# A change to a kernel

A Trainium2 kernel in Tile for eight cores. Each change is traced through the code before it is run; then its result is given, and at the end why.

## The inputs

From the reference program:

~~~python
D_MODEL = 1024
BATCH = 1
SEQ = 1024
DEPTH = 2
GRID_W = 64
CTX_LEN = 256
N_HEADS = 8
N_KV_HEADS = 2
HEAD_DIM = D_MODEL // N_HEADS
Q_PER_KV = N_HEADS // N_KV_HEADS
ROPE_THETA = 10000.0
Q_BLOCK = 128
CONV_WIDTH = D_MODEL // 2
CONV_TAPS = 3
SGU_WIDTH = D_MODEL // 2
SGU_GROUPS = 8
SGU_GROUP_DIM = SGU_WIDTH // SGU_GROUPS
CHUNK = 128
MIX_IN = 3 * CONV_WIDTH + 2 * SGU_WIDTH
MIX_OUT = CONV_WIDTH + SGU_WIDTH
FFN_HIDDEN = -(-8 * D_MODEL // (3 * 256)) * 256
ALPHA = (2.0 * DEPTH) ** 0.25
BETA = (8.0 * DEPTH) ** -0.25
N_EVEN = (DEPTH + 1) // 2
N_ODD = DEPTH // 2
LN_EPS = 1e-5
RMS_EPS = 1e-6
kernel_name = "hybrid_conv_sgu_gqa_prefix_deepnorm"
_drawn_inputs = setup_float32
def setup_float32(seed: int = 0) -> dict:
    key = jax.random.key(0)
    ks = jax.random.split(key, 21)
    f32 = jnp.float32
    nrm = lambda k, shape, s: jax.random.normal(k, shape, f32) * s
    D = D_MODEL
    return {
        "x": nrm(ks[0], (BATCH, SEQ, D), 1.0),
        "c": nrm(ks[1], (BATCH, D), 1.0),
        "ctx": nrm(ks[2], (BATCH, CTX_LEN, D), 1.0),
        "c_ctx": nrm(ks[3], (D,), 1.0),
        "ada_w": nrm(ks[4], (DEPTH, D, 6 * D), 0.5 * D ** -0.5),
        "ada_b": nrm(ks[5], (DEPTH, 6 * D), 0.01),
        "ln_g": 1.0 + nrm(ks[6], (DEPTH, 2, D), 0.05),
        "ln_b": nrm(ks[7], (DEPTH, 2, D), 0.01),
        "ffn_w_in": nrm(ks[8], (DEPTH, D, 2 * FFN_HIDDEN), D ** -0.5),
        "ffn_w_out": nrm(ks[9], (DEPTH, FFN_HIDDEN, D), BETA * FFN_HIDDEN ** -0.5),
        "mix_w_in": nrm(ks[10], (N_EVEN, D, MIX_IN), D ** -0.5),
        "conv_w": nrm(ks[11], (N_EVEN, CONV_TAPS, CONV_WIDTH), CONV_TAPS ** -0.5),
        "sgu_ln_g": 1.0 + nrm(ks[12], (N_EVEN, SGU_WIDTH), 0.05),
        "sgu_ln_b": nrm(ks[13], (N_EVEN, SGU_WIDTH), 0.01),
        "sgu_w": nrm(ks[14], (N_EVEN, SGU_GROUPS, CHUNK, CHUNK), CHUNK ** -0.5),
        "sgu_b": 1.0 + nrm(ks[15], (N_EVEN, SGU_GROUPS, CHUNK), 0.01),
        "mix_w_out": nrm(ks[16], (N_EVEN, MIX_OUT, D), BETA * MIX_OUT ** -0.5),
        "attn_w_qkv": nrm(ks[17], (N_ODD, D, (N_HEADS + 2 * N_KV_HEADS) * HEAD_DIM), D ** -0.5),
        "q_norm_g": 1.0 + nrm(ks[18], (N_ODD, HEAD_DIM), 0.05),
        "k_norm_g": 1.0 + nrm(ks[19], (N_ODD, HEAD_DIM), 0.05),
        "attn_w_out": nrm(ks[20], (N_ODD, N_HEADS * HEAD_DIM, D), BETA * (N_HEADS * HEAD_DIM) ** -0.5),
    }
def setup_float32(seed=0):
    import zlib
    import numpy as np
    out = dict(_drawn_inputs(seed))
    spreads = {}
    factors = {'ctx': 8.0,
     'c_ctx': 8.0,
     'ada_b': 8.0,
     'ln_b': 2.796,
     'sgu_ln_g': 8.0,
     'sgu_ln_b': 8.0,
     'sgu_b': 8.0,
     'q_norm_g': 8.0,
     'k_norm_g': 8.0}
    for name, (base, spread) in spreads.items():
        noise = np.random.default_rng([zlib.crc32(name.encode()), seed]).standard_normal(out[name].shape)
        drawn = base * np.exp(spread * noise) if base else spread * noise
        out[name] = __import__('jax').numpy.asarray(drawn.astype(out[name].dtype))
    for name, factor in factors.items():
        out[name] = (out[name] * factor).astype(out[name].dtype)
    return out
def setup_inputs():
    return {k: jnp.asarray(v).astype(jnp.bfloat16) for k, v in setup_float32(0).items()}
~~~

## The kernel

This version passes the check below. Parts that the changes do not touch are left out, as marked.

~~~python
import numpy as np
import ml_dtypes
from concourse import mybir, bass
from concourse.libnrt import PhysicalAddress, logical_to_physical_core_id
DBG = False
BF = mybir.dt.bfloat16
F32 = mybir.dt.float32
I32 = mybir.dt.int32
ALU = mybir.AluOpType
ACTF = mybir.ActivationFunctionType
AX = mybir.AxisListType
ALPHA = (2.0 * 2) ** 0.25
H2 = ALPHA / 2
EPS_LN = 1e-5
EPS_RMS = 1e-6
D = 1024
HID = 1408
NM = 11
SAME_DIE = [True] * 4 + [False] * 4
def input_shard_spec():
    return {
        "ffn_w_out": (None, "hbm", None),
        "attn_w_out": (None, "hbm", None),
        "sgu_w": (None, "hbm", None, None),
        "sgu_b": (None, "hbm", None),
        "conv_w": (None, None, "hbm"),
        "sgu_ln_g": (None, "hbm"),
        "sgu_ln_b": (None, "hbm"),
    }
# ... lines 30 to 43 left out
def kernel(tc, ins, outs):
    nc = tc.nc
    out = outs[0]
    V, A, G, T = nc.vector, nc.scalar, nc.gpsimd, nc.tensor
# ... lines 48 to 67 left out
    def dump(name, ap):
        if DBG:
            d = nc.dram_tensor("dbg_" + name, list(ap.shape), ap.dtype)
            nc.sync.dma_start(out=d[tuple(slice(None) for _ in ap.shape)], in_=ap)
    from contextlib import ExitStack
    with ExitStack() as es:
        cp = es.enter_context(tc.sbuf_pool(name="cp", bufs=1))
        wp = es.enter_context(tc.sbuf_pool(name="wp", bufs=1))
        ap_ = es.enter_context(tc.sbuf_pool(name="acts", bufs=1))
        tp = es.enter_context(tc.sbuf_pool(name="tmp", bufs=2))
        psa = es.enter_context(tc.psum_pool(name="psa", bufs=3))
        pb_stack = ExitStack()
        pstate = {"b": pb_stack.enter_context(tc.psum_pool(name="psb0", bufs=5)), "n": 0}
        def psum(shape, dt=F32, name="ps"):
            if pstate["b"] is None:
                return psa.tile(shape, dt, name=name, tag="ps")
            pstate["n"] += 1
            pool = psa if (pstate["n"] * 3) % 8 < 3 else pstate["b"]
            return pool.tile(shape, dt, name=name, tag="ps")
        SYNC = mybir.DependencyInfo(mybir.DependencyClass.Sync, mybir.DependencyReason.DATA)
        bulk = []
        def wload(dst, src, after=None, depth=3):
            d = nc.sync.dma_start(out=dst, in_=src)
            if len(bulk) >= depth:
                tc.add_manual_dep(d.ins, bulk[-depth].ins.name, SYNC, reason="pace bulk loads")
            if after is not None:
                tc.add_manual_dep(d.ins, after.ins.name, SYNC, reason="hold a load back")
            bulk.append(d)
        cvec = cp.tile([128, 2, 8], BF, name="cvec")
        nc.scalar.dma_start(out=cvec[:, 0, :], in_=ins["c"][0, :].rearrange("(p k) -> p k", k=8))
        nc.scalar.dma_start(out=cvec[:, 1, :], in_=ins["c_ctx"][:].rearrange("(p k) -> p k", k=8))
        idn = cp.tile([128, 128], BF, name="idn")
        nc.scalar.dma_start(out=idn[:], in_=idn_d[:, :])
        warm = cp.tile([128, 1], F32, name="warm")
        V.memset(warm[:], 0.0)
        A.activation(out=warm[:], in_=warm[:], func=ACTF.Silu)
        adaw = [wp.tile([128, 8, 256], BF, name="adaw0", tag="ada0"),
                wp.tile([128, 8, 512], BF, name="adaw1", tag="ada1"),
                None]
        atag = ["ada0", "ada1", "wB"]
        acols = [(0, 0, 256), (0, 2048, 512), (1, 0, 768)]
        adab = [cp.tile([1, 256], BF, name="adab0"), cp.tile([1, 512], BF, name="adab1"), cp.tile([1, 768], BF, name="adab2")]
        def load_ada(i, parts):
            l, c0, n = acols[i]
            if adaw[i] is None:
                adaw[i] = wp.tile([128, 8, n], BF, name=f"adaw{i}", tag=atag[i])
            src = ins["ada_w"][l, :, bass.ds(pid * n + c0, n)].rearrange("(p k) n -> p k n", k=8)
            for q in range(parts):
                k0, k1 = q * 8 // parts, (q + 1) * 8 // parts
                wload(adaw[i][:, k0:k1, :], src[:, k0:k1, :])
            nc.sync.dma_start(out=adab[i][:], in_=ins["ada_b"][l:l + 1, bass.ds(pid * n + c0, n)])
        load_ada(0, 2)
        big = ap_.tile([128, 4 * D], BF, name="big")
        xt = big[:].rearrange("p (a d) -> p a d", a=4)
        nc.sync.dma_start(out=xt[:, 0:2, :], in_=ins["x"][0, bass.ds(g * 256, 256), :].rearrange("(a p) d -> p a d", p=128))
        nc.sync.dma_start(out=xt[0:64, 2, :], in_=ins["ctx"][0, bass.ds(g * 64, 64), :])
        nc.sync.dma_start(out=xt[64:128, 2, :], in_=ins["ctx"][0, bass.ds(go * 64, 64), :])
        mw = ins["mix_w_in"]
        wv = wp.tile([128, 8, 512], BF, name="wv", tag="wA")
        wmix = wp.tile([128, 4, 8, 256], BF, name="wmix", tag="wB")
        wload(wv[:, :, 0:256], mw[0, :, bass.ds(j * 256 + 2048, 256)].rearrange("(k p) n -> p k n", p=128), depth=8)
        sT = cp.tile([128, 2, 8], BF, name="sT")
        A.activation(out=sT[:], in_=cvec[:], func=ACTF.Silu)
        nc.sync.dma_start(out=xt[0:1, 3, :], in_=ins["x"][0, bass.ds(((g * 256 + 1023) & 1023).with_bounds(min_val=0, max_val=1023), 1), :])
        nc.sync.dma_start(out=xt[1:2, 3, :], in_=ins["x"][0, bass.ds(((g * 256 + 256) & 1023).with_bounds(min_val=0, max_val=1023), 1), :])
        nc.sync.dma_start(out=xt[2:3, 3, :], in_=ins["ctx"][0, bass.ds(((g * 64 + 255) & 255).with_bounds(min_val=0, max_val=255), 1), :])
        nc.sync.dma_start(out=xt[3:4, 3, :], in_=ins["ctx"][0, bass.ds(((g * 64 + 64) & 255).with_bounds(min_val=0, max_val=255), 1), :])
        vecs = cp.tile([72, 128], BF, name="vecs")
        sw = cp.tile([128, 4, 128], BF, name="sw")
        swc = cp.tile([64, 4, 128], BF, name="swc")
        sb = cp.tile([1, 4, 128], BF, name="sb")
        sbc = cp.tile([1, 4, 64], BF, name="sbc")
        sgb = cp.tile([128, 2, 256], BF, name="sgb")
        mask = cp.tile([128, 4], F32, name="mask")
        perm = cp.tile([128, 128], BF, name="perm")
        rope = cp.tile([128, 2, 256], BF, name="rope")
        def small(dst, src):
            nc.sync.dma_start(out=dst, in_=src)
        def small_loads1():
            small(vecs[0:32, :], ins["ln_g"][:, :, :].rearrange("l i (k p) -> (l i k) p", p=128))
            small(vecs[32:64, :], ins["ln_b"][:, :, :].rearrange("l i (k p) -> (l i k) p", p=128))
            small(vecs[64:70, :], ins["conv_w"][0, :, :].rearrange("t (m p) -> (t m) p", p=128))
            small(vecs[70:71, :], ins["q_norm_g"][0:1, :])
            small(vecs[71:72, :], ins["k_norm_g"][0:1, :])
        def small_loads2():
            small(sgb[:, 0, :], ins["sgu_ln_g"][0, :].partition_broadcast(128))
            small(sgb[:, 1, :], ins["sgu_ln_b"][0, :].partition_broadcast(128))
            small(mask[:], mask_d[bass.ds(pid * 128, 128), :])
            small(sw[:], ins["sgu_w"][0].rearrange("g p q -> p g q"))
            small(sb[:], ins["sgu_b"][0:1, :, :])
            small(swc[:, :, 0:64], ins["sgu_w"][0, :, bass.ds(hf * 64, 64), bass.ds(hf * 64, 64)].rearrange("g p q -> p g q"))
            small(swc[:, :, 64:128], ins["sgu_w"][0, :, bass.ds(hf * 64, 64), bass.ds(hfo * 64, 64)].rearrange("g p q -> p g q"))
            small(sbc[:], ins["sgu_b"][0:1, :, bass.ds(hf * 64, 64)])
        wmo = wp.tile([128, 4, D], BF, name="wmo", tag="wC")
        CG = [(0, 4), (4, 4), (8, 3)]
        def load_ffn_in(l, ci, after=None):
            m0, n = CG[ci]
            w = wp.tile([128, 2, 8, n * 128], BF, name=f"fin{l}_{ci}", tag=f"fin{ci}")
            for gu in range(2):
                src = ins["ffn_w_in"][l, :, bass.ds(j * HID + gu * 2 * HID + m0 * 128, n * 128)].rearrange("(k p) n -> p k n", p=128)
                for k0 in (0, 4):
                    wload(w[:, gu, k0:k0 + 4, :], src[:, k0:k0 + 4, :], after=after)
            return w
        def load_ffn_out(l, after=None):
            wo = []
            for ci, (k0, n) in enumerate(((0, 6), (6, 5))):
                w = wp.tile([128, n, D], BF, name=f"fout{l}_{ci}", tag=f"fout{ci}")
                for q in range(0, n, 2):
                    q1 = min(q + 2, n)
                    wload(w[:, q:q1, :], ins["ffn_w_out"][l, (k0 + q) * 128:(k0 + q1) * 128, :].rearrange("(k p) n -> p k n", p=128), after=after)
                wo.append(w)
            return wo
        ones = cp.tile([128, 128], BF, name="ones")
        G.memset(ones[:], 1.0)
        onef = cp.tile([128, 128], BF, name="onef")
        G.memset(onef[:], 1.0)
        epsr = cp.tile([128, 1], F32, name="epsr")
        G.memset(epsr[:], EPS_RMS)
        lsc = cp.tile([128, 1], F32, name="lsc")
        G.memset(lsc[:], float(-0.5 * np.log(128.0)))
        TS = [128, 192]
        rcv = [[ap_.tile([128, 8, TS[s]], BF, name=f"rcv{b}_{s}") for s in range(2)] for b in range(2)] * 2
        mrow = [cp.tile([16, 2 * n], BF, name=f"mrow{i}") for i, (_, _, n) in enumerate(acols)]
        kl = ap_.tile([128, 4, 256], BF, name="kl")
        kc = ap_.tile([128, 4, 64], BF, name="kc")
        vl = ap_.tile([128, 4, 2, 128], BF, name="vl")
        vc = ap_.tile([128, 2, 128], BF, name="vc")
        fin = ap_.tile([128, 8, D], BF, name="fin", tag="fin")
# ... lines 196 to 198 left out
        with tc.collective(replica_groups=[list(range(8))], shared_outs=shared, sems=22) as cc:
            S = list(cc.sems)
            gath_sem, kv_sem, fin_sem = S[0:3], S[3], S[4:6]
            ex_sem = S[6:22]
            mods = [cp.tile([128, 48, 2], F32, name=f"mods{l}") for l in range(2)]
            def ada_send(i):
                l, c0, n = acols[i]
                mine = cp.tile([2, 2, n], BF, name=f"mine{i}", tag="mine")
                for h0 in range(0, n, 512):
                    w = min(512, n - h0)
                    p = psum([2, w], name="adaps")
                    for k in range(8):
                        T.matmul(out=p[:], lhsT=sT[:, :, k], rhs=adaw[i][:, k, h0:h0 + w], start=(k == 0), stop=False)
                    T.matmul(out=p[:], lhsT=ones[0:1, 0:2], rhs=adab[i][:, h0:h0 + w], start=False, stop=True)
                    last = V.tensor_copy(out=mine[:, 0, h0:h0 + w], in_=p[:])
                    V.tensor_tensor(out=mine[:, 1, h0:h0 + w], in0=p[:], in1=mine[:, 0, h0:h0 + w], op=ALU.subtract)
                cc.remote_dma_broadcast_einops(mrow[i][:], mine[:].rearrange("p a n -> p (a n)"), remote_sem=gath_sem[i], repeat="R p f -> S (R p) f")
                cc.wait_inc(gath_sem[i], 16, acquire=[mrow[i][:]])
                return last
            def ada_recv(i):
                l, c0, n = acols[i]
                nt = n // 128
                t0 = c0 // 128
                p = psum([128, nt, 8, 2], name="modps")
                for t in range(nt):
                    pt = p[:, t].rearrange("p r k -> p (r k)")
                    T.matmul(out=pt, lhsT=mrow[i][:, t * 128:(t + 1) * 128], rhs=idn[0:16, 0:16], start=True, stop=False)
                    T.matmul(out=pt, lhsT=mrow[i][:, n + t * 128:n + (t + 1) * 128], rhs=idn[0:16, 0:16], start=False, stop=True)
                V.tensor_copy(out=mods[l][:, t0:t0 + 8 * nt, :].rearrange("p (r t) k -> p t r k", t=nt), in_=p[:])
# ... lines 228 to 241 left out
            XW = 388
            xT = finf[:, 0:8 * XW].rearrange("p (k t) -> p k t", k=8)
            hT = finf[:, 8 * XW:16 * XW].rearrange("p (k t) -> p k t", k=8)
            for a in range(4):
                p = psum([128, 8, 128], BF, name="xps")
                w = 4 if a == 3 else 128
                for k in range(8):
                    T.transpose(out=p[:, k, 0:w], in_=xt[0:w, a, k * 128:(k + 1) * 128], identity=idn[0:w, 0:w])
                if a < 2:
                    (A.copy if a else V.tensor_copy)(out=xT[:, :, 1 + a * 128:129 + a * 128], in_=p[:])
                elif a == 2:
                    V.tensor_copy(out=xT[:, :, 259:323], in_=p[:, :, 0:64])
                    A.copy(out=xT[:, :, 324:388], in_=p[:, :, 64:128])
                else:
                    V.tensor_copy(out=xT[:, :, 0:1], in_=p[:, :, 0:1])
                    V.tensor_copy(out=xT[:, :, 257:259], in_=p[:, :, 1:3])
                    V.tensor_copy(out=xT[:, :, 323:324], in_=p[:, :, 3:4])
            ada_recv(0)
            sc1 = cp.tile([128, 8, 2], F32, name="sc1")
            V.tensor_scalar(out=sc1[:], in0=mods[0][:, 8:16, :], scalar1=1.0, scalar2=None, op0=ALU.add)
            for k in range(8):
                V.tensor_scalar(out=hT[:, k, 0:258], in0=xT[:, k, 0:258], scalar1=sc1[:, k, 0:1], scalar2=mods[0][:, k, 0:1], op0=ALU.mult, op1=ALU.add)
            for k in range(8):
                if k < 4:
                    V.tensor_scalar(out=hT[:, k, 258:388], in0=xT[:, k, 258:388], scalar1=sc1[:, k, 1:2], scalar2=mods[0][:, k, 1:2], op0=ALU.mult, op1=ALU.add)
                else:
                    A.activation(out=hT[:, k, 258:388], in_=xT[:, k, 258:388], func=ACTF.Identity, scale=sc1[:, k, 1:2], bias=mods[0][:, k, 1:2])
            ax = [ap_.tile([128, 8, TS[s]], BF, name=f"ax{s}", tag=f"axn{s}") for s in range(2)]
            G.tensor_scalar(out=ax[0][:], in0=xT[:, :, 1:129], scalar1=H2, scalar2=None, op0=ALU.mult)
            G.tensor_scalar(out=ax[1][:, :, 0:128], in0=xT[:, :, 129:257], scalar1=H2, scalar2=None, op0=ALU.mult)
            G.tensor_scalar(out=ax[1][:, :, 128:192], in0=xT[:, :, 259:323], scalar1=H2, scalar2=None, op0=ALU.mult)
            dump("hT", hT)
            pv = psum([128, 72], BF, name="vecps")
            T.transpose(out=pv[:], in_=vecs[:], identity=idn[0:72, 0:72])
            vecT = cp.tile([128, 72], F32, name="vecT")
            V.tensor_copy(out=vecT[:], in_=pv[:])
            lng = lambda l, i: vecT[:, (l * 2 + i) * 8:(l * 2 + i) * 8 + 8]
            lnb = lambda l, i: vecT[:, 32 + (l * 2 + i) * 8:32 + (l * 2 + i) * 8 + 8]
            cw = lambda t, m: vecT[:, 64 + 2 * t + m:65 + 2 * t + m]
            qg, kg = vecT[:, 70:71], vecT[:, 71:72]
            ga = cp.tile([128, 32], F32, name="ga")
            ba = cp.tile([128, 32], F32, name="ba")
            G.tensor_scalar(out=ga[:], in0=vecT[:, 0:32], scalar1=H2, scalar2=None, op0=ALU.mult)
            G.tensor_scalar(out=ba[:], in0=vecT[:, 32:64], scalar1=H2, scalar2=None, op0=ALU.mult)
            swT = cp.tile([128, 4, 128], BF, name="swT")
            p = psum([128, 4, 128], BF, name="swps")
            for i in range(4):
                T.transpose(out=p[:, i, :], in_=sw[:, i, :], identity=idn[:])
            V.tensor_copy(out=swT[:], in_=p[:])
            swcT = cp.tile([128, 4, 64], BF, name="swcT")
            p = psum([128, 4, 64], BF, name="swps2")
            for i in range(4):
                T.transpose(out=p[:, i, :], in_=swc[:, i, :], identity=idn[0:64, 0:64])
            V.tensor_copy(out=swcT[:], in_=p[:])
            def vtile(k, a):
                if a < 2:
                    return hT[:, k, 1 + a * 128:129 + a * 128]
                return vcx[:, k, :]
            vcx = finf[:, 16 * XW:16 * XW + 1024].rearrange("p (k t) -> p k t", k=8)
            G.tensor_copy(out=vcx[:, :, 0:64], in_=hT[:, :, 259:323])
            G.tensor_copy(out=vcx[:, :, 64:128], in_=hT[:, :, 324:388])
            vst = cp.tile([128, 3, 6], F32, name="vst")
            vmv = cp.tile([128, 3, 2], F32, name="vmv")
            vg = [ap_.tile([128, 512], F32, name=f"vg{a}", tag=t) for a, t in enumerate(("h0", "h1", "snd0"))]
            for a in range(3):
                p = psum([128, 512], name="vps")
                for k in range(8):
                    T.matmul(out=p[:], lhsT=vtile(k, a), rhs=wv[:, k, :], start=(k == 0), stop=(k == 7))
                A.activation(out=vg[a][:], in_=p[:], func=ACTF.Gelu)
                V.bn_stats(out=vst[:, a, :], in_=vg[a][:])
                V.bn_aggr(out=vmv[:, a, :], in_=vst[:, a, :])
            def rsqrt_small(y, v, n, nm):
                hv_ = tp.tile([128, n], F32, name=nm + "h", tag="rs_h")
                t_ = tp.tile([128, n], F32, name=nm + "t", tag="rs_t")
                V.tensor_scalar(out=y.bitcast(I32), in0=v.bitcast(I32), scalar1=-0.5, scalar2=1597463007.0, op0=ALU.mult, op1=ALU.add)
                V.tensor_scalar(out=hv_[:], in0=v, scalar1=-0.5, scalar2=None, op0=ALU.mult)
                for _ in range(2):
                    for i in range(n):
                        V.scalar_tensor_tensor(out=t_[:, i:i + 1], in0=y[:, i:i + 1], scalar=hv_[:, i:i + 1], in1=y[:, i:i + 1], op0=ALU.mult, op1=ALU.mult)
                    V.scalar_tensor_tensor(out=y, in0=t_[:], scalar=1.5, in1=y, op0=ALU.add, op1=ALU.mult)
            vve = cp.tile([128, 3], F32, name="vve")
            vrs = cp.tile([128, 3], F32, name="vrs")
            V.tensor_scalar(out=vve[:], in0=vmv[:, :, 1], scalar1=EPS_LN, scalar2=None, op0=ALU.add)
            rsqrt_small(vrs[:], vve[:], 3, "vr")
            vn = finf[:, 16 * XW + 1024:16 * XW + 1792].rearrange("p (k t) -> p k t", k=3)
            for a in range(3):
                V.tensor_scalar(out=vg[a][:, 0:256], in0=vg[a][:, 0:256], scalar1=vmv[:, a, 0:1], scalar2=vrs[:, a:a + 1], op0=ALU.subtract, op1=ALU.mult)
                V.tensor_tensor(out=vg[a][:, 0:256], in0=vg[a][:, 0:256], in1=sgb[:, 0, :], op=ALU.mult)
                V.tensor_tensor(out=vn[:, a, :], in0=vg[a][:, 0:256], in1=sgb[:, 1, :], op=ALU.add)
            dump("vn", vn)
            NW = 324
            zc = finf[:, 0:648].rearrange("p (k t) -> p k t", k=2)
            ym = [finf[:, 1296:1808].rearrange("p (k t) -> p k t", k=4), finf[:, 1808:2576].rearrange("p (k t) -> p k t", k=4)]
            def proj(w, m, n0, n1):
                p = psum([128, n1 - n0], name="mxps")
                for k in range(8):
                    T.matmul(out=p[:], lhsT=wmix[:, w, k, m * 128:(m + 1) * 128], rhs=hT[:, k, n0:n1], start=(k == 0), stop=(k == 7))
                return p
            halo = [[(0, 0)], [(1, 257), (2, 258), (3, 323)]]
            crange = [(0, 130), (128, 324)]
            segs = [[(1, 0, 128)], [(129, 0, 128), (259, 128, 64)]]
            ug = [finf[:, 648:1292].rearrange("p (k t) -> p k t", k=2), None]
            def gate_conv(s):
                n0, n1 = crange[s]
                w = n1 - n0
                for m in range(2):
                    pc = proj(0, m, n0, n1)
                    gcs = tp.tile([128, w], BF, name="gcs", tag="w1k", bufs=5)
                    A.copy(out=gcs[:], in_=pc[:])
                    ph = proj(1, m, n0, n1)
                    z = tp.tile([128, w], BF, name="zc", tag="w1k", bufs=5)
                    V.tensor_tensor(out=z[:], in0=gcs[:], in1=ph[:], op=ALU.mult)
                    for i, c in halo[s]:
                        V.tensor_scalar(out=z[:, c - n0:c - n0 + 1], in0=z[:, c - n0:c - n0 + 1], scalar1=mask[:, i:i + 1], scalar2=None, op0=ALU.mult)
                    c1 = tp.tile([128, w - 2], BF, name="c1", tag="w1k", bufs=5)
                    cv = zc[:, m, n0:n0 + w - 2]
                    V.tensor_scalar(out=c1[:], in0=z[:, 0:w - 2], scalar1=cw(0, m), scalar2=None, op0=ALU.mult)
                    V.scalar_tensor_tensor(out=cv, in0=z[:, 1:w - 1], scalar=cw(1, m), in1=c1[:], op0=ALU.mult, op1=ALU.add)
                    V.scalar_tensor_tensor(out=cv, in0=z[:, 2:w], scalar=cw(2, m), in1=cv, op0=ALU.mult, op1=ALU.add)
            def gate_out(s):
                n0, n1 = crange[s]
                for m in range(2):
                    pb = proj(2, m, n0 + 1, n1 - 1)
                    for c, d, w in segs[s]:
                        V.tensor_tensor(out=ym[s][:, m, d:d + w], in0=zc[:, m, c - 1:c - 1 + w], in1=pb[:, c - n0 - 1:c - n0 - 1 + w], op=ALU.mult)
                for m in range(2):
                    pu = proj(3, m, n0 + 1, n1 - 1)
                    A.activation(out=ug[0][:, m, n0:n1 - 2], in_=pu[:], func=ACTF.Gelu)
            def spatial(s):
                for m in range(2):
                    p = psum([128, 256], name="sps")
                    T.matmul(out=p[:], lhsT=vn[:, s, m * 128:(m + 1) * 128], rhs=swT[:, 2 * m:2 * m + 2, :].rearrange("p a q -> p (a q)"), start=True, stop=False)
                    T.matmul(out=p[:], lhsT=ones[0:1, :], rhs=sb[:, 2 * m:2 * m + 2, :].rearrange("p a q -> p (a q)"), start=False, stop=True)
                    c = 129 * s if s else 1
# ... lines 376 to 378 left out
                    if s == 0:
                        continue
                    p = psum([128, 128], name="spc")
                    T.matmul(out=p[:], lhsT=vn[:, 2, m * 128:(m + 1) * 128], rhs=swcT[:, 2 * m:2 * m + 2, :].rearrange("p a q -> p (a q)"), start=True, stop=False)
                    T.matmul(out=p[:], lhsT=ones[0:1, :], rhs=sbc[:, 2 * m:2 * m + 2, :].rearrange("p a q -> p (a q)"), start=False, stop=True)
                    for hh in range(2):
                        q0, q1 = hh * 64, hh * 64 + 64
                        V.tensor_tensor(out=ym[1][q0:q1, 2 + m, 128:192], in0=ug[0][q0:q1, m, 258:322], in1=p[q0:q1, hh * 64:hh * 64 + 64], op=ALU.mult)
            def parts_of(l, s):
                if s == 0 or l == 1:
                    return [(0, 0, 128)]
                return [(0, 0, 128), (1, 128, 192)]
            nex = [0]
            PIECES = ((0, 6), (6, 8))
            def rview(b, s, tw):
                flat = rcv[b][s][:].rearrange("p k t -> p (k t)")
                return flat[:, 0:8 * tw].rearrange("p (k t) -> p k t", k=8)
            def out_proj(b, s, l, lhs, nk, rhs, axs, gate):
                parts = parts_of(l, s)
                tw = parts[-1][2]
                snd = ap_.tile([128, 8, tw], BF, name=f"snd{b}_{s}", tag=f"snd{s}")
                for m0, m1 in PIECES:
                    for m2 in range(m0, m1, 2):
                        p = psum([128, 2, tw], name="ops")
                        for dm in range(2):
                            m = m2 + dm
                            for k in range(nk):
                                T.matmul(out=p[:, dm, :], lhsT=lhs(k, m), rhs=rhs(k), start=(k == 0), stop=(k == nk - 1))
                            for kind, a0, a1 in parts:
                                V.scalar_tensor_tensor(out=snd[:, m, a0:a1], in0=p[:, dm, a0:a1], scalar=mods[l][:, gate * 8 + m, kind:kind + 1], in1=axs[:, m, a0:a1], op0=ALU.mult, op1=ALU.add)
                    sem = ex_sem[nex[0]]
                    nex[0] += 1
                    src, dst = snd[:, m0:m1, :], rview(b, s, tw)[:, m0:m1, :]
                    for arm in tc.SwitchCoreId([mybir.EngineType.Pool], n=128):
                        pa = PhysicalAddress.from_phys(arm.pa.phys ^ 1)
                        cc.remote_dma(dst, src, remote_sem=sem, pid=pa.pnc, routing_id=pa.rid, dma_engine_mask=0xffff)
                    cc.wait_inc(sem, 16, acquire=[dst], expected_ns=1200)
                return snd
            def ln_stats(b, s, l, snd):
                parts = parts_of(l, s)
                np_, tw = len(parts), parts[-1][2]
                z = rview(b, s, tw)
                for m0, m1 in PIECES:
                    zadd = V.tensor_tensor(out=z[:, m0:m1, 0:tw], in0=snd[:, m0:m1, 0:tw], in1=z[:, m0:m1, 0:tw], op=ALU.add)
                gp = psum([128, np_, 129], name="gram")
                for i, (kind, a0, a1) in enumerate(parts):
                    c0 = a1 - 128
                    for k in range(8):
                        T.matmul(out=gp[:, i, 0:128], lhsT=z[:, k, c0:c0 + 128], rhs=z[:, k, c0:c0 + 128], start=(k == 0), stop=(k == 7))
                    for k in range(8):
                        T.matmul(out=gp[:, i, 128:129], lhsT=z[:, k, c0:c0 + 128], rhs=ones[:, 0:1], start=(k == 0), stop=(k == 7))
                st = tp.tile([128, 4, 2], F32, name="st", tag="st")
                junk = tp.tile([128, 128], BF, name="junk", tag="junk", bufs=1)
                for i in range(np_):
                    V.scalar_tensor_tensor(out=junk[:], in0=gp[:, i, 0:128], scalar=1.0 / D, in1=idn[:], op0=ALU.mult, op1=ALU.mult, accum_out=st[:, 0, i:i + 1])
                nmu, va, rs = (tp.tile([128, np_], F32, name=nm, tag=nm) for nm in ("nmu", "va", "rs"))
                V.tensor_scalar(out=nmu[:], in0=gp[:, :, 128], scalar1=-1.0 / D, scalar2=None, op0=ALU.mult)
                for i in range(np_):
                    V.scalar_tensor_tensor(out=va[:, i:i + 1], in0=nmu[:, i:i + 1], scalar=nmu[:, i:i + 1], in1=st[:, 0, i:i + 1], op0=ALU.mult, op1=ALU.subtract, reverse1=True)
                V.tensor_scalar(out=va[:], in0=va[:], scalar1=0.0, scalar2=EPS_LN, op0=ALU.max, op1=ALU.add)
                rsqrt_small(rs[:], va[:], np_, "rn")
                dg = tp.tile([128, 2, tw], BF, name="dg", tag="dg")
                for i, (kind, a0, a1) in enumerate(parts):
                    eye = idn[:, 128 - (a1 - a0):128]
                    V.tensor_scalar(out=dg[:, 0, a0:a1], in0=eye, scalar1=rs[:, i:i + 1], scalar2=None, op0=ALU.mult)
                    V.tensor_scalar(out=dg[:, 1, a0:a1], in0=eye, scalar1=rs[:, i:i + 1], scalar2=nmu[:, i:i + 1], op0=ALU.mult, op1=ALU.mult)
                rp = psum([128, 2, tw], name="rmps")
                T.matmul(out=rp[:].rearrange("p a q -> p (a q)"), lhsT=ones[:], rhs=dg[:].rearrange("p a q -> p (a q)"), start=True, stop=True)
                rm = tp.tile([128, 2, tw], BF, name="rm", tag="rm")
                A.copy(out=rm[:], in_=rp[:])
                t = z
                V.tensor_tensor(out=t[:, :, 0:tw], in0=z[:, :, 0:tw], in1=rm[:, 0:1, :].broadcast_to([128, 8, tw]), op=ALU.mult)
                V.tensor_tensor(out=t[:, :, 0:tw], in0=t[:, :, 0:tw], in1=rm[:, 1:2, :].broadcast_to([128, 8, tw]), op=ALU.add)
                return t, zadd
            def derive(lo, i, ln_, sh, sc, nm):
                Gt = cp.tile([128, 8, 2], F32, name="G" + nm)
                Bt = cp.tile([128, 8, 2], F32, name="B" + nm)
                s1 = tp.tile([128, 8, 2], F32, name="s1", tag="s1")
                G.tensor_scalar(out=s1[:], in0=mods[ln_][:, sc * 8:sc * 8 + 8, :], scalar1=1.0, scalar2=None, op0=ALU.add)
                for kind in range(2):
                    G.tensor_tensor(out=Gt[:, :, kind], in0=s1[:, :, kind], in1=lng(lo, i), op=ALU.mult)
                    G.tensor_tensor(out=Bt[:, :, kind], in0=s1[:, :, kind], in1=lnb(lo, i), op=ALU.mult)
                G.tensor_tensor(out=Bt[:], in0=Bt[:], in1=mods[ln_][:, sh * 8:sh * 8 + 8, :], op=ALU.add)
                return Gt, Bt
            def affine(b, s, l, t, GB, li, want_ax, ax_ctx):
                parts = parts_of(l, s)
                h = ap_.tile([128, 8, TS[s]], BF, name=f"h{b}_{s}", tag=f"h{s}")
                axn = ap_.tile([128, 8, TS[s]], BF, name=f"axn{b}_{s}", tag=f"axn{s}")
                Gt, Bt = GB
                for k in range(8):
                    for kind, a0, a1 in parts:
                        if kind == 1 or (s == 0 and k in (3, 5, 7)):
                            A.activation(out=h[:, k, a0:a1], in_=t[:, k, a0:a1], func=ACTF.Identity, scale=Gt[:, k, kind:kind + 1], bias=Bt[:, k, kind:kind + 1])
                        else:
                            V.tensor_scalar(out=h[:, k, a0:a1], in0=t[:, k, a0:a1], scalar1=Gt[:, k, kind:kind + 1], scalar2=Bt[:, k, kind:kind + 1], op0=ALU.mult, op1=ALU.add)
                a1 = parts[-1][2] if ax_ctx else 128
                for k in range(8):
                    G.tensor_scalar(out=axn[:, k, 0:a1], in0=t[:, k, 0:a1], scalar1=ga[:, li * 8 + k:li * 8 + k + 1], scalar2=ba[:, li * 8 + k:li * 8 + k + 1], op0=ALU.mult, op1=ALU.add)
                return h, axn
            hidv = [big[:, 0:NM * 128].rearrange("p (m t) -> p m t", m=NM), big[:, NM * 128:NM * 320].rearrange("p (m t) -> p m t", m=NM)]
            def ffn_in(b, s, l, h, wi):
                tw = parts_of(l, s)[-1][2]
                hid = hidv[s]
                for ms in ([[0, 1]] if s == 0 else [[0], [1]]) + [[m] for m in range(2, NM)]:
                    if len(ms) > 1:
                        pg = [[psum([128, tw], name="fpg")[:] for _ in range(2)] for _ in ms]
                    else:
                        one = psum([128, 2, tw], name="fps")
                        pg = [[one[:, 0, :], one[:, 1, :]]]
                    order = [(k, i, gu) for k in range(8) for i in range(len(ms)) for gu in range(2)]
                    if len(ms) == 1:
                        order.sort(key=lambda o: (o[2], o[0]))
                    for k, i, gu in order:
                        ci = 0 if ms[i] < 4 else (1 if ms[i] < 8 else 2)
                        mm = ms[i] - CG[ci][0]
                        T.matmul(out=pg[i][gu], lhsT=wi[ci][:, gu, k, mm * 128:(mm + 1) * 128], rhs=h[:, k, 0:tw], start=(k == 0), stop=(k == 7))
                    for m, p in zip(ms, pg):
                        sg = tp.tile([128, tw], BF, name="sg", tag="sg", bufs=3)
                        A.activation(out=sg[:], in_=p[0], func=ACTF.Silu)
                        V.tensor_tensor(out=hid[:, m, 0:tw], in0=sg[:], in1=p[1], op=ALU.mult)
                return hid
            def fo(wo):
                return lambda k, m: (wo[0][:, k, m * 128:(m + 1) * 128] if k < 6 else wo[1][:, k - 6, m * 128:(m + 1) * 128])
            gate_conv(0)
            gate_out(0)
            ada_send(1)
            ada_recv(1)
            GB00 = derive(0, 0, 0, 3, 4, "00")
            gate_conv(1)
            spatial(0)
            lhs_m = lambda k, m: wmo[:, k, m * 128:(m + 1) * 128]
            hs, axs, snds = [None] * 2, [None] * 2, [None] * 2
            snds[0] = out_proj(0, 0, 0, lhs_m, 4, lambda k: ym[0][:, k, :], ax[0], 2)
            gate_out(1)
            spatial(1)
            snds[1] = out_proj(0, 1, 0, lhs_m, 4, lambda k: ym[1][:, k, :], ax[1], 2)
            for s in range(2):
                t, held = ln_stats(0, s, 0, snds[s])
                hs[s], axs[s] = affine(0, s, 0, t, GB00, 0, True, True)
            dump("h1_0", hs[0][:])
            dump("h1_1", hs[1][:])
# ... lines 520 to 527 left out
            wqkv = wp.tile([128, 8, 768], BF, name="wqkv", tag="wB")
            aw = ins["attn_w_qkv"]
            for c0, c1, src in ((0, 128, j * 128 + 1024), (128, 256, j * 128 + 1280), (256, 512, j * 512), (512, 768, j * 512 + 256)):
                wload(wqkv[:, :, c0:c1], aw[0, :, bass.ds(src, c1 - c0)].rearrange("(k p) n -> p k n", p=128))
            wao = wp.tile([128, 4, D], BF, name="wao", tag="wA")
            for q in range(2):
                wload(wao[:, 2 * q:2 * q + 2, :], ins["attn_w_out"][0, 256 * q:256 * q + 256, :].rearrange("(k p) n -> p k n", p=128))
            snds = [out_proj(1, s, 0, fo(fout0), NM, lambda k, s=s: hids[s][:, k, :], axs[s], 5) for s in range(2)]
            for s in range(2):
                t, _ = ln_stats(1, s, 0, snds[s])
                hs[s], axs[s] = affine(1, s, 0, t, GB01, 1, True, False)
            dump("h2_0", hs[0][:])
            dump("h2_1", hs[1][:])
            qT = [ap_.tile([128, 4, 128], BF, name=f"qT{s}") for s in range(2)]
            rq = [cp.tile([128, 4], F32, name=f"rq{s}") for s in range(2)]
            nrq = [cp.tile([128, 4], F32, name=f"nrq{s}") for s in range(2)]
            def rope_apply(dst, src, nh, s, nm):
                pp = psum([128, nh, 128], name="rpps")
                T.matmul(out=pp[:].rearrange("p a q -> p (a q)"), lhsT=perm[:], rhs=src.rearrange("p a q -> p (a q)"), start=True, stop=True)
                a = tp.tile([128, nh, 128], BF, name=nm + "a", tag="w1k", bufs=5)
                bq = tp.tile([128, nh, 128], BF, name=nm + "b", tag="w1k", bufs=5)
                C = rope[:, 0:1, s * 128:(s + 1) * 128].broadcast_to([128, nh, 128])
                Sn = rope[:, 1:2, s * 128:(s + 1) * 128].broadcast_to([128, nh, 128])
                V.tensor_tensor(out=bq[:], in0=pp[:], in1=Sn, op=ALU.mult)
                V.tensor_tensor(out=a[:], in0=src, in1=C, op=ALU.mult)
                V.tensor_tensor(out=dst, in0=a[:], in1=bq[:], op=ALU.add)
            pin = nc.scalar.preload_act_table_set("natural_log_exp_and_others")
            tc.keep_in_program_order(pin)
            NOSYNC = mybir.DependencyInfo(mybir.DependencyClass.NoSync, mybir.DependencyReason.DATA)
            def ln_act(**kw):
                i = A.activation(func=ACTF.Ln, **kw)
                tc.add_manual_dep(i.ins, pin.ins.name, NOSYNC, reason="table set")
            for s in range(2):
# ... lines 561 to 565 left out
                k2 = tp.tile([128, tw], BF, name="k2", tag="k2", bufs=1)
# ... lines 567 to 569 left out
                lk = tp.tile([128, tw], F32, name="lk", tag="lk", bufs=1)
                ln_act(out=lk[:], in_=pss[:], scale=1.0 / 128, bias=epsr[:])
                A.activation(out=lk[:], in_=lk[:], func=ACTF.Exp, scale=-0.5)
                kn = tp.tile([128, 1, 128], BF, name="kn", tag="kn", bufs=1)
# ... lines 574 to 596 left out
            for s in range(2):
# ... lines 598 to 602 left out
                qn = tp.tile([128, 4, 128], BF, name="qn", tag="w1k", bufs=5)
                qop = V.tensor_scalar(out=qn[:], in0=pq[:], scalar1=qg, scalar2=None, op0=ALU.mult)
                q2 = tp.tile([128, 4, 128], BF, name="q2", tag="w1k", bufs=5)
# ... lines 606 to 609 left out
                lq = tp.tile([128, 4], F32, name="lq", tag="lq")
# ... lines 611 to 619 left out
            att = wp.tile([128, 4 * 1280], BF, name="att", tag="wC")
            atv = att[:].rearrange("p (b a q) -> p b a q", b=4, a=10)
            oT = [ap_.tile([128, 4, 128], BF, name=f"oT{s}") for s in range(2)]
# ... lines 623 to 629 left out
            Sb = sp_pool.tile([128, 2, 1280], F32, name="scores")
# ... lines 631 to 633 left out
            def scores(u):
# ... lines 635 to 640 left out
                mx = tp.tile([128, 1], F32, name="mx", tag="mx")
                V.reduce_max(out=mx[:], in_=sp, axis=AX.X)
                nb = tp.tile([128, 1], F32, name="nb", tag="nb")
                V.tensor_tensor(out=nb[:], in0=mx[:], in1=nrq[s][:, hd:hd + 1], op=ALU.mult)
                P = atv[:, u % 2]
                sm = tp.tile([128, 1], F32, name="sm", tag="sm")
# ... lines 647 to 650 left out
            def values(u):
                s, hd = divmod(u, 4)
                P, sm = state.pop(u)
                if hd == 0:
                    otoks[s] = tp.tile([128, 4, 128], BF, name="otok", tag="w1k", bufs=5)
                rs_ = tp.tile([128, 1], F32, name="rs_", tag="rs_")
                V.reciprocal(out=rs_[:], in_=sm[:])
                PT = atv[:, 2 + u % 2]
# ... lines 659 to 690 left out
            for s in range(2):
                t, _ = ln_stats(3, s, 1, snds[s])
                xo = ap_.tile([128, 8, TS[s]], BF, name=f"xo{s}", tag=f"h{s}")
# ... lines 694 to 718 left out
~~~

## The check

Each version is built for the chip and then run in the instruction-level simulator with its race detector on. The run must end, and the outputs must be finite and agree with the reference within bounds. A version can fail by a data race, a semaphore race, a deadlock, NaN or inf, wrong values, a read of memory that it has not written, or a refusal by the build. The simulator fills memory that was never written with NaN and refuses most reads of bytes that still belong to an earlier tile. Tile gives a tile its slot at its first write; tiles of one tag take their slots in the order in which the code first writes them, while other ready work may be reordered; a deadlock over slots is found when the kernel is built.

## Change 1, to the kernel above

~~~diff
--- before.py
+++ after.py
@@ -106,7 +106,7 @@
                 None]
         atag = ["ada0", "ada1", "wB"]
         acols = [(0, 0, 256), (0, 2048, 512), (1, 0, 768)]
-        adab = [cp.tile([1, 256], BF, name="adab0"), cp.tile([1, 512], BF, name="adab1"), cp.tile([1, 768], BF, name="adab2")]
+        adab = [None] * 3
         def load_ada(i, parts):
             l, c0, n = acols[i]
             if adaw[i] is None:
@@ -115,6 +115,7 @@
             for q in range(parts):
                 k0, k1 = q * 8 // parts, (q + 1) * 8 // parts
                 wload(adaw[i][:, k0:k1, :], src[:, k0:k1, :])
+            adab[i] = cp.tile([1, n], BF, name=f"adab{i}", tag="adab")
             nc.sync.dma_start(out=adab[i][:], in_=ins["ada_b"][l:l + 1, bass.ds(pid * n + c0, n)])
         load_ada(0, 2)
         big = ap_.tile([128, 4 * D], BF, name="big")
@@ -266,33 +267,11 @@
                     V.tensor_scalar(out=hT[:, k, 258:388], in0=xT[:, k, 258:388], scalar1=sc1[:, k, 1:2], scalar2=mods[0][:, k, 1:2], op0=ALU.mult, op1=ALU.add)
                 else:
                     A.activation(out=hT[:, k, 258:388], in_=xT[:, k, 258:388], func=ACTF.Identity, scale=sc1[:, k, 1:2], bias=mods[0][:, k, 1:2])
-            ax = [ap_.tile([128, 8, TS[s]], BF, name=f"ax{s}", tag=f"axn{s}") for s in range(2)]
-            G.tensor_scalar(out=ax[0][:], in0=xT[:, :, 1:129], scalar1=H2, scalar2=None, op0=ALU.mult)
-            G.tensor_scalar(out=ax[1][:, :, 0:128], in0=xT[:, :, 129:257], scalar1=H2, scalar2=None, op0=ALU.mult)
-            G.tensor_scalar(out=ax[1][:, :, 128:192], in0=xT[:, :, 259:323], scalar1=H2, scalar2=None, op0=ALU.mult)
+            ax = [ap_.tile([128, 8, TS[s]], BF, name=f"ax{s}", tag=f"axn{s}", bufs=2) for s in range(2)]
+            G.tensor_scalar(out=ax[0][:], in0=xT[:, :, 1:129], scalar1=ALPHA, scalar2=None, op0=ALU.mult)
+            G.tensor_scalar(out=ax[1][:, :, 0:128], in0=xT[:, :, 129:257], scalar1=ALPHA, scalar2=None, op0=ALU.mult)
+            G.tensor_scalar(out=ax[1][:, :, 128:192], in0=xT[:, :, 259:323], scalar1=ALPHA, scalar2=None, op0=ALU.mult)
             dump("hT", hT)
-            pv = psum([128, 72], BF, name="vecps")
-            T.transpose(out=pv[:], in_=vecs[:], identity=idn[0:72, 0:72])
-            vecT = cp.tile([128, 72], F32, name="vecT")
-            V.tensor_copy(out=vecT[:], in_=pv[:])
-            lng = lambda l, i: vecT[:, (l * 2 + i) * 8:(l * 2 + i) * 8 + 8]
-            lnb = lambda l, i: vecT[:, 32 + (l * 2 + i) * 8:32 + (l * 2 + i) * 8 + 8]
-            cw = lambda t, m: vecT[:, 64 + 2 * t + m:65 + 2 * t + m]
-            qg, kg = vecT[:, 70:71], vecT[:, 71:72]
-            ga = cp.tile([128, 32], F32, name="ga")
-            ba = cp.tile([128, 32], F32, name="ba")
-            G.tensor_scalar(out=ga[:], in0=vecT[:, 0:32], scalar1=H2, scalar2=None, op0=ALU.mult)
-            G.tensor_scalar(out=ba[:], in0=vecT[:, 32:64], scalar1=H2, scalar2=None, op0=ALU.mult)
-            swT = cp.tile([128, 4, 128], BF, name="swT")
-            p = psum([128, 4, 128], BF, name="swps")
-            for i in range(4):
-                T.transpose(out=p[:, i, :], in_=sw[:, i, :], identity=idn[:])
-            V.tensor_copy(out=swT[:], in_=p[:])
-            swcT = cp.tile([128, 4, 64], BF, name="swcT")
-            p = psum([128, 4, 64], BF, name="swps2")
-            for i in range(4):
-                T.transpose(out=p[:, i, :], in_=swc[:, i, :], identity=idn[0:64, 0:64])
-            V.tensor_copy(out=swcT[:], in_=p[:])
             def vtile(k, a):
                 if a < 2:
                     return hT[:, k, 1 + a * 128:129 + a * 128]
@@ -319,6 +298,18 @@
                     for i in range(n):
                         V.scalar_tensor_tensor(out=t_[:, i:i + 1], in0=y[:, i:i + 1], scalar=hv_[:, i:i + 1], in1=y[:, i:i + 1], op0=ALU.mult, op1=ALU.mult)
                     V.scalar_tensor_tensor(out=y, in0=t_[:], scalar=1.5, in1=y, op0=ALU.add, op1=ALU.mult)
+            pv = psum([128, 72], BF, name="vecps")
+            T.transpose(out=pv[:], in_=vecs[:], identity=idn[0:72, 0:72])
+            vecT = cp.tile([128, 72], F32, name="vecT")
+            V.tensor_copy(out=vecT[:], in_=pv[:])
+            lng = lambda l, i: vecT[:, (l * 2 + i) * 8:(l * 2 + i) * 8 + 8]
+            lnb = lambda l, i: vecT[:, 32 + (l * 2 + i) * 8:32 + (l * 2 + i) * 8 + 8]
+            cw = lambda t, m: vecT[:, 64 + 2 * t + m:65 + 2 * t + m]
+            qg, kg = vecT[:, 70:71], vecT[:, 71:72]
+            ga = cp.tile([128, 32], F32, name="ga")
+            ba = cp.tile([128, 32], F32, name="ba")
+            G.tensor_scalar(out=ga[:], in0=vecT[:, 0:32], scalar1=ALPHA, scalar2=None, op0=ALU.mult)
+            G.tensor_scalar(out=ba[:], in0=vecT[:, 32:64], scalar1=ALPHA, scalar2=None, op0=ALU.mult)
             vve = cp.tile([128, 3], F32, name="vve")
             vrs = cp.tile([128, 3], F32, name="vrs")
             V.tensor_scalar(out=vve[:], in0=vmv[:, :, 1], scalar1=EPS_LN, scalar2=None, op0=ALU.add)
@@ -351,13 +342,14 @@
                     ph = proj(1, m, n0, n1)
                     z = tp.tile([128, w], BF, name="zc", tag="w1k", bufs=5)
                     V.tensor_tensor(out=z[:], in0=gcs[:], in1=ph[:], op=ALU.mult)
+                    E = V
                     for i, c in halo[s]:
-                        V.tensor_scalar(out=z[:, c - n0:c - n0 + 1], in0=z[:, c - n0:c - n0 + 1], scalar1=mask[:, i:i + 1], scalar2=None, op0=ALU.mult)
+                        E.tensor_scalar(out=z[:, c - n0:c - n0 + 1], in0=z[:, c - n0:c - n0 + 1], scalar1=mask[:, i:i + 1], scalar2=None, op0=ALU.mult)
                     c1 = tp.tile([128, w - 2], BF, name="c1", tag="w1k", bufs=5)
                     cv = zc[:, m, n0:n0 + w - 2]
-                    V.tensor_scalar(out=c1[:], in0=z[:, 0:w - 2], scalar1=cw(0, m), scalar2=None, op0=ALU.mult)
-                    V.scalar_tensor_tensor(out=cv, in0=z[:, 1:w - 1], scalar=cw(1, m), in1=c1[:], op0=ALU.mult, op1=ALU.add)
-                    V.scalar_tensor_tensor(out=cv, in0=z[:, 2:w], scalar=cw(2, m), in1=cv, op0=ALU.mult, op1=ALU.add)
+                    E.tensor_scalar(out=c1[:], in0=z[:, 0:w - 2], scalar1=cw(0, m), scalar2=None, op0=ALU.mult)
+                    E.scalar_tensor_tensor(out=cv, in0=z[:, 1:w - 1], scalar=cw(1, m), in1=c1[:], op0=ALU.mult, op1=ALU.add)
+                    E.scalar_tensor_tensor(out=cv, in0=z[:, 2:w], scalar=cw(2, m), in1=cv, op0=ALU.mult, op1=ALU.add)
             def gate_out(s):
                 n0, n1 = crange[s]
                 for m in range(2):
@@ -405,7 +397,7 @@
                             for k in range(nk):
                                 T.matmul(out=p[:, dm, :], lhsT=lhs(k, m), rhs=rhs(k), start=(k == 0), stop=(k == nk - 1))
                             for kind, a0, a1 in parts:
-                                V.scalar_tensor_tensor(out=snd[:, m, a0:a1], in0=p[:, dm, a0:a1], scalar=mods[l][:, gate * 8 + m, kind:kind + 1], in1=axs[:, m, a0:a1], op0=ALU.mult, op1=ALU.add)
+                                A.activation(out=snd[:, m, a0:a1], in_=p[:, dm, a0:a1], func=ACTF.Copy, scale=mods[l][:, gate * 8 + m, kind:kind + 1])
                     sem = ex_sem[nex[0]]
                     nex[0] += 1
                     src, dst = snd[:, m0:m1, :], rview(b, s, tw)[:, m0:m1, :]
@@ -413,13 +405,15 @@
                         pa = PhysicalAddress.from_phys(arm.pa.phys ^ 1)
                         cc.remote_dma(dst, src, remote_sem=sem, pid=pa.pnc, routing_id=pa.rid, dma_engine_mask=0xffff)
                     cc.wait_inc(sem, 16, acquire=[dst], expected_ns=1200)
-                return snd
-            def ln_stats(b, s, l, snd):
+                for m0, m1 in PIECES:
+                    V.tensor_tensor(out=axs[:, m0:m1, 0:tw], in0=snd[:, m0:m1, :], in1=axs[:, m0:m1, 0:tw], op=ALU.add)
+                return axs
+            def ln_stats(b, s, l, own):
                 parts = parts_of(l, s)
                 np_, tw = len(parts), parts[-1][2]
-                z = rview(b, s, tw)
+                z, got = own, rview(b, s, tw)
                 for m0, m1 in PIECES:
-                    zadd = V.tensor_tensor(out=z[:, m0:m1, 0:tw], in0=snd[:, m0:m1, 0:tw], in1=z[:, m0:m1, 0:tw], op=ALU.add)
+                    zadd = V.tensor_tensor(out=z[:, m0:m1, 0:tw], in0=own[:, m0:m1, 0:tw], in1=got[:, m0:m1, 0:tw], op=ALU.add)
                 gp = psum([128, np_, 129], name="gram")
                 for i, (kind, a0, a1) in enumerate(parts):
                     c0 = a1 - 128
@@ -463,7 +457,7 @@
             def affine(b, s, l, t, GB, li, want_ax, ax_ctx):
                 parts = parts_of(l, s)
                 h = ap_.tile([128, 8, TS[s]], BF, name=f"h{b}_{s}", tag=f"h{s}")
-                axn = ap_.tile([128, 8, TS[s]], BF, name=f"axn{b}_{s}", tag=f"axn{s}")
+                axn = ap_.tile([128, 8, TS[s]], BF, name=f"axn{b}_{s}", tag=f"axn{s}", bufs=2)
                 Gt, Bt = GB
                 for k in range(8):
                     for kind, a0, a1 in parts:
@@ -501,6 +495,16 @@
                 return lambda k, m: (wo[0][:, k, m * 128:(m + 1) * 128] if k < 6 else wo[1][:, k - 6, m * 128:(m + 1) * 128])
             gate_conv(0)
             gate_out(0)
+            swT = cp.tile([128, 4, 128], BF, name="swT")
+            p = psum([128, 4, 128], BF, name="swps")
+            for i in range(4):
+                T.transpose(out=p[:, i, :], in_=sw[:, i, :], identity=idn[:])
+            V.tensor_copy(out=swT[:], in_=p[:])
+            swcT = cp.tile([128, 4, 64], BF, name="swcT")
+            p = psum([128, 4, 64], BF, name="swps2")
+            for i in range(4):
+                T.transpose(out=p[:, i, :], in_=swc[:, i, :], identity=idn[0:64, 0:64])
+            V.tensor_copy(out=swcT[:], in_=p[:])
             ada_send(1)
             ada_recv(1)
             GB00 = derive(0, 0, 0, 3, 4, "00")
~~~

### Trace

1. The hunks in order.
 - `adab` becomes `[None] * 3`; `load_ada` makes each tile under the one tag `adab` in `cp` (bufs=1).
 - `ax` gets `bufs=2` on tags `axn0`/`axn1`; its factor goes from `H2` to `ALPHA`.
 - The `vecT`, `ga`, `ba` block moves below `rsqrt_small`, and `ga`/`ba` use `ALPHA`. The `swT`/`swcT` block moves behind `gate_out(0)`.
 - `gate_conv` uses `E = V`.
 - `out_proj` evacuates PSUM with `A.activation(... Copy, scale=...)`, later adds `snd` into `axs`, and returns `axs`.
 - `ln_stats` sums `own + got` into `own`.
 - `axn` in `affine` gets `bufs=2`.

2. The `adab` slot. `adab0` (512 B) is written by the sync DMA and read by the last matmul of `ada_send(0)`. `adab1` (1024 B) gets its slot at its first write, after that matmul. Can this close a cycle? `ada_send(0)` needs `adaw0`, `sT`, `ones` and `adab0`, none of which depends on `adab1`. The pacing edges run only between `bulk` loads, and the `adab` DMA is not in `bulk`. `adab2` (1536 B) waits for `ada_send(1)`, which needs `adaw1` and `adab1` and sends before anything that `adaw2` feeds. The remaining `load_ada` calls are not printed; on either side of `ada_send(0)` the edges point one way. No cycle appears.

3. The `axn` slots. For s=0, `ax0` takes slot 0; `axn0_0` takes slot 1 while `t`, which is now `ax0` itself, is still read by `affine`. With one slot this would be circular, because `axn` is written from `t`. `axn1_0` takes slot 0 after the last read of `ax0` in `affine(0, 0)`. The next one takes slot 1 after `affine(1, 0)` has read `axn0_0`. Two slots cover every trip, and both creators of the tag state `bufs=2`.

4. Arithmetic of the residual. Before, each core sent `partial + H2*x`, so the sum of two held `ALPHA*x`. Now `snd` holds only the gated partial, `axs` holds `ALPHA*x + own partial`, and `got` is the partner's partial. `z = own + got` again carries `ALPHA*x` once. `ga` and `ba` feed the next `axn`, also with `ALPHA`. Is any printed path left at half? No printed line uses `H2` any more. The sum is rounded to bf16 once more, and the two cores round in different order; that is a difference on the order of bf16 rounding.

5. Shapes. Trip b=0, s=1: tw=192, `snd` is [128,8,192], `axs[:, m0:m1, 0:192]` matches. Middle, b=1, s=1: `ax_ctx=True` at b=0 wrote all 192 columns, and 192 are read. Layer 1, s=1: tw=128, `ax_ctx=False` wrote columns 0 to 127, and the add reads `0:128`. In `ln_stats`, c0 = 128 - 128 = 0, and the second part has c0 = 192 - 128 = 64, both inside. Every `z` use there is sliced to `0:tw` or by c0, so the unwritten columns 128 to 191 are not read. Lines 694 to 718, which consume the last `t`, are left out; nothing can be said of their slicing.

6. New ScalarE operand. `in_` is PSUM F32, `out` is SBUF BF, `scale` is a [128,1] F32 slice of `mods`. The Trainium skill gives ACTIVATE a per-partition pointer scale and lets ScalarE read PSUM. It also lists copy among the functions filling every table set, so the `pin` of `natural_log_exp_and_others` is not disturbed. It does not say anything against a pointer scale with Copy.

7. Receive buffers. `rcv[b]` is used again at b+2. Could the partner's write for b=2 meet a read of b=0 here? The local read is now only `zadd(0, s)`. The partner sends (2, s) after its `h1_s`, which needs this core's `snd(1, s)`, which needs `hid`, `h0_s`, then `t`, which follows both `zadd` pieces. Formerly `rcv` was also the normalised tile, read up to `affine`; the window has become shorter. Semaphores `ex_sem[0..15]` keep two per call: eight calls use sixteen, and the increments of 16 are unchanged.

8. `snd` reuse. Its readers are the remote DMA and the new V adds; both are traced accesses, so the write of `snd(1, s)` by A is held behind them. -step case: the new adds read `snd` and do not depend on the arrival, so they do not lengthen the wait for the `snd` slot.

9. Moved blocks. First uses: `cw` in `gate_conv(0)`, `lng` in `derive`, `ga` in `affine`, `swT` in `spatial(0)`. Each definition still comes earlier: `vecT` before `vve`, `swT` before `ada_send(1)`. The PSUM call counter `n` changes in order but not in total, so later calls keep their pools. Of any four consecutive calls at most two fall in `psa` (3 slots) and three in `psb0` (5), enough for the four live `fpg` tiles. `E = V` alters nothing.

10. Space, in bytes per partition. Growth is 2048 + 3072 for `axn`, less 1536 for `adab`: net +3584. Printed tiles before: `wp` 4096+8192+8192+16384+10240+16384+16384+12288+12288+10240 = 114688; `acts` 59392 (`big` 8192, `rcv` 10240, k and v 5120, `fin` 16384, `axn`, `h` and `snd` 5120 each, `qT` and `oT` 4096); `cp` about 23008; `tmp` about 11840 (with `k2` and `lk` taken at 192 columns). Sum about 208928; after the change about 212512. The usable space of about 208 KiB is about 212,800. Is that a refusal? The printed total stays some 300 bytes under, but tiles in left-out lines are not counted and some `cp` and `tmp` entries are estimates. The sum closes neither way with certainty; sharing `adab` lowers it by the amount that keeps it under.

11. Weighing. No ordering, value or slot fault follows from the printed lines. The riskiest new access is the in-place use of `axs` as `z` while `axn` is being produced from it, closed by `bufs=2` in `affine`. The tight space total is the main residual risk, a refusal by the build, followed by unseen consumers of `t`. The forecast is that the version should pass.

Verdict before the run: it passes the check (chance of passing: 75 in 100).

### Result

The version passed the check.

## Why change 1 passed

A near version failed with a data race:

~~~text
concourse.bass_interp.WorkerRaceCondition: Worker process crashed during simulation: 1 (exit code 1), 2 (exit code 1), 3 (exit code 1), 4 (exit code 1), 6 (exit code 1)
Worker 1 raised bass_rust.RaceCondition: Multi-core race on rcv1_1_164: prior op issued by core 0, current op issued by core 1 (detected on core 0)
WRITE(rcv1_1_164) without proper synchronization with prior op READ(rcv1_1_164) which is core 0 Pool instruction #60, but this WRITE is only synchronized with core 0 Pool instructions through #59.
[cut]
~~~

From that version to this one:

~~~diff
--- before.py
+++ after.py
@@ -107,5 +107,5 @@
         atag = ["ada0", "ada1", "wB"]
         acols = [(0, 0, 256), (0, 2048, 512), (1, 0, 768)]
-        adab = [cp.tile([1, 256], BF, name="adab0"), cp.tile([1, 512], BF, name="adab1"), cp.tile([1, 768], BF, name="adab2")]
+        adab = [None] * 3
         def load_ada(i, parts):
             l, c0, n = acols[i]
@@ -116,4 +116,5 @@
                 k0, k1 = q * 8 // parts, (q + 1) * 8 // parts
                 wload(adaw[i][:, k0:k1, :], src[:, k0:k1, :])
+            adab[i] = cp.tile([1, n], BF, name=f"adab{i}", tag="adab")
             nc.sync.dma_start(out=adab[i][:], in_=ins["ada_b"][l:l + 1, bass.ds(pid * n + c0, n)])
         load_ada(0, 2)
@@ -267,5 +268,5 @@
                 else:
                     A.activation(out=hT[:, k, 258:388], in_=xT[:, k, 258:388], func=ACTF.Identity, scale=sc1[:, k, 1:2], bias=mods[0][:, k, 1:2])
-            ax = [ap_.tile([128, 8, TS[s]], BF, name=f"ax{s}", tag=f"axn{s}") for s in range(2)]
+            ax = [ap_.tile([128, 8, TS[s]], BF, name=f"ax{s}", tag=f"axn{s}", bufs=2) for s in range(2)]
             G.tensor_scalar(out=ax[0][:], in0=xT[:, :, 1:129], scalar1=ALPHA, scalar2=None, op0=ALU.mult)
             G.tensor_scalar(out=ax[1][:, :, 0:128], in0=xT[:, :, 129:257], scalar1=ALPHA, scalar2=None, op0=ALU.mult)
@@ -411,7 +412,7 @@
                 parts = parts_of(l, s)
                 np_, tw = len(parts), parts[-1][2]
-                z = rview(b, s, tw)
+                z, got = own, rview(b, s, tw)
                 for m0, m1 in PIECES:
-                    zadd = V.tensor_tensor(out=z[:, m0:m1, 0:tw], in0=own[:, m0:m1, 0:tw], in1=z[:, m0:m1, 0:tw], op=ALU.add)
+                    zadd = V.tensor_tensor(out=z[:, m0:m1, 0:tw], in0=own[:, m0:m1, 0:tw], in1=got[:, m0:m1, 0:tw], op=ALU.add)
                 gp = psum([128, np_, 129], name="gram")
                 for i, (kind, a0, a1) in enumerate(parts):
@@ -457,5 +458,5 @@
                 parts = parts_of(l, s)
                 h = ap_.tile([128, 8, TS[s]], BF, name=f"h{b}_{s}", tag=f"h{s}")
-                axn = ap_.tile([128, 8, TS[s]], BF, name=f"axn{b}_{s}", tag=f"axn{s}")
+                axn = ap_.tile([128, 8, TS[s]], BF, name=f"axn{b}_{s}", tag=f"axn{s}", bufs=2)
                 Gt, Bt = GB
                 for k in range(8):
~~~

The easiest place to break was `rcv`, which `* 2` reuses: b=3 writes the tiles of b=1. In the near version `z = rview(b, s, tw)` was normalised in place, and `affine` then read it on Pool, `G.tensor_scalar(out=axn[:, k, 0:a1], in0=t[:, k, 0:a1], ...)`. The message names core 1's write into `rcv1_1_164` against core 0's Pool read #60, likely one of those reads in `affine(1, 1)`.

The kernel before change 1 also read `rcv` there. It was protected because `out_proj` added `in1=axs` before sending, so the b=2 send waited for `axn`, and the partner's b=3 write followed that send. Evacuation by `A.activation(..., func=ACTF.Copy, ...)` removes that wait: `axs` is added after the send.

This version has `z, got = own, rview(b, s, tw)`. The last printed local read of `rcv` is `zadd`; Pool reads core-local `axs`. `zadd` feeds `t` and `h`, and through partly left-out attention the b=2 send that the partner's b=3 data needs. `bufs=2` lets `axn` be written while `t` is the earlier tile of its tag. The rule, from the message: the remote write must be ordered after the last local read.

On a chip. No chip run of this version is shown, and a pass in the simulator leaves that open.

The trace in hindsight. The forecast was right. Step 7 decided it: "The local read is now only `zadd(0, s)`", with the chain through the partner's need of `snd(1, s)`. It traced b=0 to b=2, while the near run failed on `rcv1_1`, reused at b=3, and it did not state that the send had lost its dependency on `axn`. Step 11 ranked the in-place `axs` as riskiest instead.

Recounted, the slot order of step 3, the pool pattern of step 9 (two and three of four) and step 10's +3584 hold. The pass settles the space doubt of step 10 and the slot doubt of step 2, both of which rested on left-out lines.

To carry over. When a change takes an operand out of what a core sends, list each local read of the receive buffer that was ordered before the partner's next write only through that operand, reads on other engines included.
